# A change to a kernel

A Trainium2 kernel in raw Bass. Each change is traced through the code before it is run; then its result is given, and at the end why.

## The inputs

From the reference program:

~~~python
D_MODEL = 1024
BATCH = 1
SEQ = 256
DEPTH = 2
N_META = 16
GRID_W = 64
Q_BLOCK = 128
HEAD_DIM = 64
A_HEADS = D_MODEL // 256
A_VDIM = 2 * HEAD_DIM
B_HEADS = D_MODEL // 128
B_KV_HEADS = 2
C_HEADS = D_MODEL // 64
C_KV_HEADS = 2
WINDOW = 128
D_FF = 4 * D_MODEL
REL_BUCKETS = 32
REL_MAX_DIST = 128
REL_HEADS = A_HEADS + C_HEADS
ROPE_THETA = 10000.0
ROPE_AXIS_DIM = HEAD_DIM // 2
EPS = 1e-6
NEG_INF = -1e30
N_EVEN = (DEPTH + 1) // 2
N_ODD = DEPTH // 2
A_Q = A_HEADS * 2 * HEAD_DIM
A_K = A_HEADS * 2 * HEAD_DIM
A_V = A_HEADS * A_VDIM
B_Q = B_HEADS * HEAD_DIM
B_K = B_KV_HEADS * HEAD_DIM
B_V = B_KV_HEADS * HEAD_DIM
EVEN_SPLITS = (A_Q, A_Q + A_K, A_Q + A_K + A_V, A_Q + A_K + A_V + B_Q, A_Q + A_K + A_V + B_Q + B_K)
EVEN_IN = A_Q + A_K + A_V + B_Q + B_K + B_V
EVEN_MIX = A_HEADS * A_VDIM + B_HEADS * HEAD_DIM
C_Q = C_HEADS * HEAD_DIM
C_K = C_KV_HEADS * HEAD_DIM
ODD_SPLITS = (C_Q, C_Q + C_K)
ODD_IN = C_Q + 2 * C_K
ODD_MIX = C_HEADS * HEAD_DIM
def setup_inputs(seed=0):
    out = dict(first_inputs(seed))
    for name, value in second_inputs(seed + 1).items():
        if name != "x":
            out[name + "_2"] = value
    return out
def setup_inputs(seed=0):
    import zlib
    import numpy as np
    out = dict(_drawn_inputs(seed))
    spreads = {}
    factors = {'qk_norm': 2.93,
     'sinks': 8.0,
     'kv_norm_2': 4.58,
     'attn_norm_2': 8.0,
     'router_group_b_2': 6.098,
     'router_expert_b_2': 8.0}
    for name, (base, spread) in spreads.items():
        noise = np.random.default_rng([zlib.crc32(name.encode()), seed]).standard_normal(out[name].shape)
        drawn = base * np.exp(spread * noise) if base else spread * noise
        out[name] = __import__('jax').numpy.asarray(drawn.astype(out[name].dtype))
    for name, factor in factors.items():
        out[name] = (out[name] * factor).astype(out[name].dtype)
    return out
~~~

## The kernel

This version passes the check below. Parts that the changes do not touch are left out, as marked.

~~~python
import math
from contextlib import ExitStack
import numpy as np
import concourse.bass as bass
from concourse import mybir
F32 = mybir.dt.float32
F32R = mybir.dt.float32r
I32 = mybir.dt.int32
BF16 = mybir.dt.bfloat16
ALU = mybir.AluOpType
ACT = mybir.ActivationFunctionType
AX = mybir.AxisListType
P = 128
D = 1024
KC = D // P
META, REAL = 16, 256
T0 = META + REAL
# ... lines 18 to 21 left out
TILE = 4096
# ... lines 23 to 56 left out
NGAIN = 8 * len(GAINS) + 3
# ... lines 58 to 64 left out
def constants():
    f = np.float32
    c = np.zeros((P, NCONST), f)
    def put(name, a):
        c[:, CONST[name][0]:CONST[name][1]] = a
# ... lines 70 to 83 left out
    rows = np.concatenate([np.zeros(META), i // 64]).astype(f)
# ... lines 85 to 122 left out
    first, room = np.zeros(EXPERTS, f), np.zeros(EXPERTS, f)
    for at, (step, row, rows) in enumerate(list(FIXED_ROWS) + [RANK_ROWS[r] for r in BY_PLACE]):
        first[at], room[at] = P * step + row, rows
# ... lines 126 to 136 left out
def program(nc, A, out, dbg=None):
    ctx = ExitStack()
    def sb(name, shape, dt=F32):
        return ctx.enter_context(nc.sbuf_tensor(name, shape, dt))
    def sem(name):
        return ctx.enter_context(nc.semaphore(name))
    uses, last_on = {}, [None] * 8
    count = {"full": 0, "act": 0, "dve": 0, "sum": 0}
    def plan(key, by, *banks, drained=None, parts=1):
        before = {}
        for b in banks:
            if last_on[b]:
                e, n = last_on[b]
                before[e] = max(before.get(e, 0), n)
        count["full"] += parts
        if drained is None:
            count[by] += 1
            drained = count[by]
        assert key not in uses, key
        uses[key] = dict(full=count["full"], drained=drained, by=by, before=before, banks=banks)
        for b in banks:
            last_on[b] = (by, drained)
    turn = [0]
    quarters, quarter_of, read, segment_end = [], {}, [], {}
    def plan_quarter(name, j, q, full):
        quarter_of[name, j, q] = len(quarters)
        quarters.append((name, j, q))
        read.append(full)
    def plan_columns(name, n, by, per, j, q):
        plan_next((name, n), by, parts=per)
# ... lines 167 to 169 left out
    def plan_next(key, by, n=1, parts=1):
# ... lines 171 to 198 left out
    def plan_first_stage():
# ... lines 200 to 219 left out
        drained = {}
# ... lines 221 to 225 left out
        def put(key, *banks):
            by, n = drained[key]
            if not banks:
                banks = (6 + two[0] % 2,)
                two[0] += 1
            plan(key, by, *banks, drained=n)
# ... lines 232 to 236 left out
        def half(key, first):
# ... lines 238 to 299 left out
    def plan_window_stage():
# ... lines 301 to 313 left out
        drained = {}
# ... lines 315 to 319 left out
        def put(key, *banks):
            by, n = drained[key]
            if not banks:
                banks = (6 + two[0] % 2,)
                two[0] += 1
            plan(key, by, *banks, drained=n)
        def block(key, j, q, name="in1"):
# ... lines 327 to 354 left out
    def mlp_full(l, what, b, q, parts=0):
# ... lines 356 to 360 left out
    def mlp_full_any(l, what, b, q, parts=0):
# ... lines 362 to 388 left out
    for j in range(4):
        plan_next(("ret_v", j), "act", 2, parts=4)
        uses["ret_v", j]["quarter"] = len(quarters)
        for q in range(4):
            plan_quarter("ret_in", 4 + j, q, uses["ret_v", j]["full"] - 3 + q)
    for h in range(RET_H):
        plan_next(("ret_s", h), "dve")
    for n in range(8):
        plan_columns("ret_g", n, "dve", 2, 8 + n // 2, 2 * (n % 2))
        if 1 <= n <= RET_H:
            plan_next(("ret_sq", n - 1), "act")
        if n < RET_H:
            plan_next(("ret_o", n), "act", 2)
    turn[0] = 0
    for n in range(8):
        plan_columns("ret_out", n, "dve", 2, n // 2, 2 * (n % 2))
# ... lines 405 to 419 stand in the diff
            plan(("moe_acc", l, b), "dve", 4 + b)
        turn[0] = 0
    plan_moe(0)
    for n in range(4):
# ... lines 424 to 433 left out
    def plan_block_stage():
# ... lines 435 to 448 left out
        drained = {}
# ... lines 450 to 454 left out
        def put(key, *banks, parts=1):
            by, n = drained[key]
            if not banks:
                banks = (4 + four[0] % 4,)
                four[0] += 1
            plan(key, by, *banks, drained=n, parts=parts)
        def fill(key):
            if key[0] == "mv":
                put(key)
            elif key[0] == "mq":
                n = key[1]
                put(key, parts=2)
                for c in range(2):
                    plan_quarter("wq", n // 2, 2 * (n % 2) + c, count["full"] - 1 + c)
# ... lines 469 to 475 stand in the diff
            fill(key)
        put(("mqrot", 0))
        for s in range(HEADS2 + 3):
            if s < HEADS2:
# ... lines 480 to 488 left out
        for key in [("woa", 2), ("woa", 3)] + [("wo", n) for n in range(4)]:
# ... lines 490 to 497 left out
    for key in LOADS:
# ... lines 499 to 514 left out
        if key in PLAIN:
            return psum_full, uses[PLAIN[key]]["full"]
        return wl_ready, 1 + max(c for (name, j, q), c in quarter_of.items() if (name, j) == key)
    with nc.sbuf_tensor("ring", [P, SLOTS, TILE], F32) as ring:
# ... lines 519 to 523 left out
    gain = sb("gains_sb", [P, NGAIN])
    with nc.sbuf_tensor("in_tokens", [P, 5 * 512], F32) as in_tokens:
        pass
    hT = sb("hT", [P, KC, T0])
    xn = sb("xn", [P, KC, T0])
    SW = T0 + 1
    with nc.sbuf_tensor("ahead_a", [P, TILE], F32) as ahead_a:
        pass
    xh = sb("x_high", [P, KC, T0], F32R)
    with nc.sbuf_tensor("x_low", [P, KC, T0], F32R) as xl:
# ... lines 534 to 539 left out
    with nc.sbuf_tensor("before_hidden", [P, MLP_AT], F32):
        with nc.sbuf_tensor("hidden_high", [P, 2, 4, T0], F32R) as hh, \
             nc.sbuf_tensor("hidden_low", [P, 2, 4, T0], F32R) as hl:
            pass
    with nc.sbuf_tensor("before_low", [P, GATE_AT - 2 * KC * REAL], F32):
        with nc.sbuf_tensor("ret_low", [P, 2 * KC, REAL], F32R) as yl, \
             nc.sbuf_tensor("ret_high", [P, 2 * KC, REAL], F32R) as yh:
            pass
    EXPERT_AT = ARENA - 2048 - REAL
    AHEAD_AT = 0
    RANK_AT = AHEAD_AT + TILE + 6768
    with nc.sbuf_tensor("before_experts", [P, EXPERT_AT], F32):
        with nc.sbuf_tensor("results_high", [P, D], F32R) as yeh, \
             nc.sbuf_tensor("results_low", [P, D], F32R) as yel, \
             nc.sbuf_tensor("slot_token", [P, REAL], F32R) as oht:
            pass
    with nc.sbuf_tensor("before_rank", [P, RANK_AT], F32):
        with nc.sbuf_tensor("rank_weights", [P, 2, P], BF16) as rank_w, nc.sbuf_tensor("sel16", [P, 2, 16], BF16) as sel16:
# ... lines 558 to 561 left out
    def const(name, *dims):
        a = cst[:, CONST[name][0]:CONST[name][1]]
        return a.rearrange("p (a b) -> p a b", a=dims[0]) if dims else a
# ... lines 565 to 659 left out
    raw2 = area(8 * REAL, 8, REAL, at=AHEAD_AT + TILE)
# ... lines 661 to 699 left out
    after = area(4 * PAIRS, 4, PAIRS)
# ... lines 701 to 719 left out
    rw = [router[:, l, 0:160].rearrange("p (k n) -> p k n", k=8) for l in range(2)]
# ... lines 721 to 734 left out
    psum = ctx.enter_context(nc.psum_tensor("psum", [P, 8, 512], F32))
# ... lines 736 to 739 left out
    psum_full, act_drained, dve_drained = sem("psum_full"), sem("act_drained"), sem("dve_drained")
    folded = sem("folded")
    sum_full, sum_drained, r_ready = sem("sum_full"), sem("sum_drained"), sem("r_ready")
    drained = {"act": act_drained, "dve": dve_drained, "sum": sum_drained}
    pool_squared, gate_scaled, both_summed = sem("pool_squared"), sem("gate_scaled"), sem("both_summed")
    w_full = [sem(f"w_full{s}") for s in range(DENSE_SLOTS)]
    x_loaded, const_loaded, small_loaded = sem("x_loaded"), sem("const_loaded"), sem("small_loaded")
    oneh_loaded, tables_loaded, gains_loaded = sem("oneh_loaded"), sem("tables_loaded"), sem("gains_loaded")
    relrow_ready, relrow_saved, bias_a_loaded, bias_c_loaded = (sem("relrow_ready"), sem("relrow_saved"),
                                                               sem("bias_a_loaded"), sem("bias_c_loaded"))
    sq_ready, xn_ready, h_normed = sem("sq_ready"), sem("xn_ready"), sem("h_normed")
    dve_chain, act_chain = sem("dve_chain"), sem("act_chain")
    late_loaded, again_loaded, x_squared = sem("late_loaded"), sem("again_loaded"), sem("x_squared")
    headsq_ready, qk_normed, rope_done = sem("headsq_ready"), sem("qk_normed"), sem("rope_done")
    lam_exp, lam_prod, eps_set, zero_col = sem("lam_exp"), sem("lam_prod"), sem("eps_set"), sem("zero_col")
    max_ready, exp_done, probs_ready = sem("max_ready"), sem("exp_done"), sem("probs_ready")
    bias_masked, meta_saved, least = sem("bias_masked"), sem("meta_saved"), sem("least")
    subsq_ready, sub_done = sem("subsq_ready"), sem("sub_done")
    hid_ready, hh_ready, hl_ready = sem("hid_ready"), sem("hh_ready"), sem("hl_ready")
    wh_ready, wl_ready = sem("wh_ready"), sem("wl_ready")
    xh_ready, xl_ready = sem("xh_ready"), sem("xl_ready")
    ret_rot, ret_sT, ret_osq, ret_y = sem("ret_rot"), sem("ret_sT"), sem("ret_osq"), sem("ret_y")
    ret_scaled, gate_done = sem("ret_scaled"), sem("gate_done")
# ... lines 763 to 768 stand in the diff
    moe = [dict((n, sem(f"moe{l}_{n}")) for n in
                ("pe", "onehot", "xe_act", "xe_dve", "oht", "silu", "hidden", "turned", "y_high", "y_low",
                 "chain", "half", "four_gates", "kept"))
           for l in range(2)]
    moe_w = [[sem(f"moe{l}_w{s}") for s in range(SLOTS + 4)] for l in range(2)]
    moe_half = [{s: sem(f"moe{l}_half{s}") for s in (0, 3, 4, 5)} for l in range(2)]
    out_ready, out_saved = sem("out_ready"), sem("out_saved")
# ... lines 776 to 781 left out
    def from_moe(l):
        return lambda c: (dve_drained, uses["moe_acc", l, c // 2]["drained"])
# ... lines 784 to 801 left out
    split_base, a = {}, 0
    for name in SPLITS:
        split_base[name] = a
# ... lines 805 to 820 left out
        return 2 if key[0] in ("ret_qk", "ret_g", "ret_out", "mk", "mq") else 1
# ... lines 822 to 826 left out
    def _(sp):
        def load(key, extra=None):
# ... lines 829 to 833 left out
                    sp.wait_ge(*tile_free(t["after"]))
            sp.dma_start(ring[:, t["slot"], :], A["w_dense"][t["n"], :, :]).then_inc(w_full[t["slot"]], 16)
        late = CONST["decay"][0]
        def load_mlp(l):
# ... lines 838 to 844 left out
            with sp.Fori(1, FFB // 2) as i:
                for j in range(4):
                    sp.wait_ge(wl_ready, i * 16 + (MLP[l]["quarter"] + 4 * j + 4 - 16))
# ... lines 848 to 855 left out
        def load_experts(l):
            dense = uses["moe", l, "tiles"]
            def take_slot(s):
# ... lines 859 to 862 left out
                elif s == 7:
                    sp.wait_ge(*((rope_done, 14) if l else (xl_ready, split_base["ret"] + 16)))
# ... lines 865 to 880 left out
            sp.wait_ge(moe[l]["kept"], 1)
# ... lines 882 to 887 left out
            def half(s, src, x, done):
# ... lines 889 to 972 left out
        sp.dma_start(hT[:, :, :], A["x"][:, :, :]).then_inc(x_loaded, 16)
        sp.dma_start(gain[:, :], A["gains"][:, :]).then_inc(gains_loaded, 16)
        sp.dma_start(cst[:, 0:2 * P], A["constants"][:, 0:2 * P]).then_inc(const_loaded, 16)
        for key in LOADS:
# ... lines 977 to 997 left out
        for c in range(KC):
            sp.wait_ge(out_ready, c // 2 + 1)
            sp.dma_start(out[c * P:(c + 1) * P, :], hT[:, c, META:T0]).then_inc(out_saved, 16)
        sp.wait_ge(out_saved, 16 * KC)
    @block.gpsimd
    def _(pool):
        pool.wait_ge(x_loaded, 16)
        for c in range(KC):
            pool.tensor_tensor(xn[:, c, :], hT[:, c, :], hT[:, c, :], ALU.mult).then_inc(x_squared, 1)
# ... lines 1007 to 1054 left out
        def fold(i):
            c0, T, _, _ = NORMS[i]
            for x in range(2 if i == 5 else 1):
                part = squares2 if x else xn[:, :, c0:c0 + T]
# ... lines 1059 to 1062 left out
                        pool.wait_ge(folded, FOLDS[i] + 7 * x + c - 1)
                    pool.tensor_tensor(part[:, 0, :], part[:, 0, :], part[:, c, :], ALU.add).then_inc(folded, 1)
        fold(1)
        pool.wait_ge(dve_drained, uses["ob", 7]["drained"])
# ... lines 1067 to 1077 stand in the diff
            for e, n in uses[key]["before"].items():
                pe.wait_ge(drained[e], n)
            return psum[:, uses[key]["banks"][0], :] if len(uses[key].get("banks", [0])) == 1 else None
        def got(key):
            pe.wait_ge(drained[uses[key]["by"]], uses[key]["drained"])
# ... lines 1083 to 1086 left out
        def three(o, c, k, cols, high, low, start, stop):
            pe.matmul(o, wl[:, c % 4, cols], high, start=start, stop=False)
            pe.matmul(o, wh[:, c % 4, cols], low, start=False, stop=False)
            return pe.matmul(o, wh[:, c % 4, cols], high, start=False, stop=stop)
# ... lines 1091 to 1093 left out
        def columns(key, high, low, T, split=None, idle=0):
# ... lines 1095 to 1098 left out
            for c in range(per):
                pe.wait_ge(wl_ready, c0 + c + 1)
                for k in range(KC):
                    if split is not None and c == 0:
                        pe.wait_ge(xl_ready, split_base[split] + (k + 1))
# ... lines 1104 to 1106 left out
        def opening(split, blocks, one_bank, high, low):
            b = split_base[split]
            (o0, c0), (o1, c1) = blocks
            def product(o, c, part, k, x, start=False, stop=False):
                return pe.matmul(o, part[:, c % 4, k * P:(k + 1) * P], x[:, k, :], start=start, stop=stop,
                                 skip_group_check=True)
            pe.wait_ge(wl_ready, c0 + 1)
# ... lines 1114 to 1119 left out
            for k in range(KC):
                pe.wait_ge(xl_ready, b + (k + 1))
# ... lines 1122 to 1125 left out
            pe.wait_ge(wl_ready, c1 + 1)
# ... lines 1127 to 1129 left out
        def open_pair(key, high, low, split, idle=0):
# ... lines 1131 to 1134 left out
        def rows(key, w, first, n, x, a, b):
# ... lines 1136 to 1140 left out
        def sums(i, parts=(0,), whole=True):
# ... lines 1142 to 1157 left out
        def heads_square(n):
            o = take(("headsq", n))
            pe.wait_ge(headsq_ready, 1 if n == 4 else n + 2)
            pe.matmul(o[:, 0:T0], const("blk64"), xn[:, n, :], start=True, stop=True).then_inc(psum_full, 1)
# ... lines 1162 to 1227 left out
        for key, a, b in (("relrow_a", 0, 512), ("relrow_b", 512, NREL)):
# ... lines 1229 to 1333 left out
        xhr, xlr = xh[:, :, META:T0], xl[:, :, META:T0]
# ... lines 1335 to 1383 left out
        def half_product1(key, chunks, first, last):
            o = take(key) if first else psum[:, uses[key]["banks"][0], :]
            c0 = uses[key]["quarter"]
            pe.wait_ge(wl_ready, c0 + 1)
            for k in chunks:
                pe.wait_ge(xl_ready, split_base["att1"] + k + 1)
                for c in range(2):
# ... lines 1391 to 1393 left out
                    mm = pe.matmul(o[:, c * REAL:(c + 1) * REAL], wh[:, c0 % 4, w], xlr[:, k, :], start=False, stop=False,
                                   skip_group_check=True)
# ... lines 1396 to 1430 left out
        for j in range(4):
            take(("ret_v", j))
            b0, c0 = uses["ret_v", j]["banks"][0], uses["ret_v", j]["quarter"]
            for q in range(4):
                pe.wait_ge(wl_ready, c0 + q + 1)
# ... lines 1436 to 1459 left out
        def ret_values(h):
# ... lines 1461 to 1465 left out
            for c in range(4):
                o = psum[:, b0 + c // 2, REAL * (c % 2):REAL * (c % 2) + REAL]
                e = 512 * h + P * c
                pe.matmul(o, rv[:, 0, e:e + P], rs_[:, h, 0:REAL], start=True, stop=True)
                mm = pe.matmul(o[:, P:REAL], rv[:, 1, e:e + P], rs_[:, h, REAL:384],
                               start=False, stop=True, skip_group_check=True)
            mm.then_inc(psum_full, 1)
        for n in range(8):
            columns(("ret_g", n), xhr, xlr, REAL)
            if 1 <= n <= RET_H:
                ret_square(n - 1)
            if n < RET_H:
                ret_values(n)
# ... lines 1479 to 1492 stand in the diff
                pe.wait_ge(small_loaded, 48)
                take(("logit", 0))
                router_scores(0, (0, 1))
            if n == 7:
                router_scores(0, (2, 3))
            half = slice(8 * (n // 4), 8 * (n // 4) + 8)
            o = take(("ret_out", n))
            c0 = uses["ret_out", n]["quarter"]
            for c in range(2):
                pe.wait_ge(wl_ready, c0 + c + 1)
                for k in range(KC):
                    if n % 4 == 0 and c == 0 and k % 4 == 0:
                        pe.wait_ge(xl_ready, split_base["ret"] + 8 * (n // 4) + k + 4)
                    mm = three(o[:, c * REAL:(c + 1) * REAL], c0 + c, k, slice(k * P, (k + 1) * P), yh[:, half, :][:, k, :],
                               yl[:, half, :][:, k, :], k == 0, k == KC - 1)
                mm.then_inc(psum_full, 1)
                if n == 7 and c == 0:
# ... lines 1510 to 1528 stand in the diff
            before, ones = rank_w[:, 0, :], rank_w[:, 1, :]
            pe.matmul(o[:, 0:16], before, sel16[:, 0, :], start=True, stop=True)
            pe.matmul(o[:, 16:32], ones, sel16[:, 0, :], start=True, stop=False)
# ... lines 1532 to 1537 stand in the diff
                        mm = pe.matmul(psum[:, 4 + c // 2, REAL * (c % 2):REAL * (c % 2) + REAL],
                                       part[:, c * P:(c + 1) * P], oht[:, :], start=False, stop=done and high == 1,
                                       skip_group_check=True)
                    if done and c % 2:
                        mm.then_inc(psum_full, 1)
                return mm
            def gather(first=False):
                for c in range(KC):
                    for tt in range(2):
                        mm = pe.matmul(psum[:, c // 4, P * (c % 4):P * (c % 4) + P], xnat[:, tt, c * P:(c + 1) * P],
                                       oh[:, tt, :], start=(tt == 0), stop=(tt == 1))
                    if first and c == 3:
                        mm.then_inc(M["half"], 1)
                mm.then_inc(M["pe"], 5 if first else 1)
            HALVES = ((0, HALF, 0), (HALF, P, 1))
            WIDE = ((0, 32, 0), (32, 64, 0), (64, 96, 0), (96, P, 1))
            ALONE = ((0, P, 0),)
            SMALL = ((0, 32, 0), (32, 64, 1), (64, 96, 2), (96, P, 2))
            FOUR = ((0, 32, 0), (32, 64, 1), (64, 96, 2), (96, P, 3))
            def spread_over(ranges, w, per, bank, x_, k, cols, start, stop):
# ... lines 1558 to 1570 stand in the diff
                pe.matmul(o, const("ones"), dg[:, :, :, :].rearrange("p a b q -> p (a b q)"), start=True,
                          stop=True).then_inc(psum_full, 1)
                o = take(("slotw", l))
                pe.wait_ge(slotw_in, l + 1)
                for tt in range(2):
                    for kk in range(2):
                        mm = pe.matmul(o[:, 0:PAIRS], mdoh[:, 2 * tt + kk, :], cw[:, 2 * tt + kk, :],
                                       start=(tt + kk == 0), stop=(tt + kk == 2))
                mm.then_inc(psum_full, 1)
            def step(p, ranges, gates, ups, downs, first=False, split=False, downs_split=None, last=False):
                pe.wait_ge(M["xe_act"], p + 1)
                for g, tiles in enumerate((gates, ups)):
# ... lines 1583 to 1617 left out
                for x in range(8):
                    f, half = (x // 2, x % 2) if x < 4 or not last else (2 + x % 2, x // 2 - 2)
# ... lines 1620 to 1641 left out
            for half in range(2):
                pe.wait_ge(M["y_low"], extra + (STEPS + 1 + half))
# ... lines 1644 to 1662 left out
        def values2(j, tt):
            rows(("mv", j, tt), weights(("kv", 2 + j)), 0, 512, xn, META + tt * P, META + (tt + 1) * P)
        def half_product2(key, chunks):
            o = take(key)
            c0 = uses[key]["quarter"]
            pe.wait_ge(wl_ready, c0 + 1)
            for k in chunks:
                pe.wait_ge(xl_ready, split_base["moba"] + k + 1)
                for c in range(2):
                    w = slice(2 * P * (k % 4) + P * c, 2 * P * (k % 4) + P * c + P)
                    out_ = o[:, c * REAL:(c + 1) * REAL]
                    pe.matmul(out_, wl[:, c0 % 4, w], xhr[:, k, :], start=(k == chunks[0] and c == 0), stop=False,
                              skip_group_check=True)
                    pe.matmul(out_, wh[:, c0 % 4, w], xlr[:, k, :], start=False, stop=False, skip_group_check=True)
# ... lines 1677 to 1682 stand in the diff
        columns(("mq", 1), xhr, xlr, REAL)
        turned("mq", 0, mtmp[:, 0, :])
        for s in range(HEADS2 + 3):
            if s < HEADS2:
# ... lines 1687 to 1707 left out
            if s >= 3:
                g = s - 3
                o = take(("mpv", g))
                got(("mv", g // 4, 1))
                got(("mturn", g))
                pe.matmul(o[:, 0:REAL], mv[:, 0, g * P:g * P + P], mpT[:, g % 2, 0:REAL], start=True, stop=True)
                pe.matmul(o[:, P:REAL], mv[:, 1, g * P:g * P + P], mpT[:, g % 2, REAL:384], start=False, stop=True,
                          skip_group_check=True).then_inc(psum_full, 1)
        for n in (2, 3):
            half_product2(("woa", n), range(4))
        for n in range(4):
            if n == 2:
                take(("logit", 1))
# ... lines 1721 to 1727 stand in the diff
            pe.wait_ge(sq_ready, sq_base[10] + c // 2 + 1)
            mm = pe.matmul(o[:, 0:REAL], const("ones"), xn[:, c, META:T0], start=(c == 0), stop=(c == KC - 1))
        mm.then_inc(psum_full, 1)
    @block.scalar
    def _(act):
# ... lines 1733 to 1737 left out
        def full(key):
            act.wait_ge(psum_full, uses[key]["full"])
            b = uses[key]["banks"]
            return psum[:, b[0], :] if len(b) == 1 else psum[:, b[0]:b[0] + 2, :]
        def drain(key, dst, src, func=ACT.Copy, **kw):
# ... lines 1743 to 1760 left out
        def stay_ahead(key):
            split_weights(uses[key]["quarter"] + quarters_of(key) + AHEAD)
# ... lines 1763 to 1768 left out
        def spread(i, last_read, quarter):
            c0, T, g, src = NORMS[i]
            act.wait_ge(*last_read)
            for c in range(KC):
                act.wait_ge(*src(c))
                act.activation(xh[:, c, c0:c0 + T], hT[:, c, c0:c0 + T], ACT.Copy,
                               scale=gain[:, 8 * g + c:8 * g + c + 1]).then_inc(xh_ready, 1)
                if i in (2, 5):
                    act.activation(xn[:, c, c0:c0 + T], hT[:, c, c0:c0 + T], ACT.Square).then_inc(sq_ready, 1)
            for c in range(KC if i not in (2, 5) else 0):
                act.activation(xn[:, c, c0:c0 + T], hT[:, c, c0:c0 + T], ACT.Square).then_inc(sq_ready, 1)
            split_weights(quarter + AHEAD + 1)
            if i == 5:
                for c in range(KC):
                    act.activation(squares2[:, c, :], hT[:, c, c0:c0 + T], ACT.Square,
                                   scale=gain[:, 8 * 4 + c:8 * 4 + c + 1]).then_inc(sq_ready, 1)
# ... lines 1785 to 1793 left out
        for c in range(KC):
            act.activation(xh[:, c, :], hT[:, c, :], ACT.Copy, scale=gain[:, c:c + 1]).then_inc(xh_ready, 1)
# ... lines 1796 to 1799 left out
        def square_heads(n):
            act.wait_ge(dve_drained, uses[("qb", n) if n < 4 else ("kb", 0)]["drained"])
            act.activation(xn[:, n, :], qb[:, n, :] if n < 4 else kraw, ACT.Square).then_inc(headsq_ready, 1)
# ... lines 1803 to 1959 left out
        for s in range(N1 + 3):
# ... lines 1961 to 1972 left out
            for c in SPLIT1.get(s, ()):
                act.wait_ge(act_drained, uses["pv1", c]["drained"])
                act.wait_ge(psum_full, uses["qc", 7]["full"])
                act.activation(xh[:, c, META:T0], xn[:, c, META:T0], ACT.Copy).then_inc(xh_ready, 1)
# ... lines 1977 to 1983 left out
            if pv1(s) is not None:
                drain(("pv1", pv1(s)), xn[:, pv1(s), META:T0], lambda o: o[:, 0:REAL])
        act.wait_ge(act_drained, uses["pv1", 7]["drained"])
        act.activation(xh[:, 7, META:T0], xn[:, 7, META:T0], ACT.Copy).then_inc(xh_ready, 1)
# ... lines 1988 to 2006 left out
        def gated(g):
            act.wait_ge(ret_y, g + 1)
            for c in range(4 * g, 4 * g + 4):
                act.activation(yh[:, c, :], ro[:, c, :], ACT.Copy).then_inc(xh_ready, 1)
        for n in range(8):
# ... lines 2012 to 2017 left out
            if n < RET_H:
# ... lines 2019 to 2021 left out
                act.activation(rtmp, ro[:, 4 * n:4 * n + 4, :], ACT.Square).then_inc(ret_osq, 1)
# ... lines 2023 to 2029 left out
                gated(1)
        silu(7)
        stay_ahead(("ret_out", 0))
        gated(2)
# ... lines 2034 to 2044 stand in the diff
        def experts(l):
            M = moe[l]
            act.activation(warm, eps[:, 0:1], ACT.Sqrt)
            act.wait_ge(rtok_sq, 2 * l + 1)
            act.activation(rtok, rtok, ACT.Sqrt).then_inc(rtok_sq, 1)
            act.wait_ge(rtok_ready, l + 1)
            for n in range(4):
                drain(("nat", l, n), xnat[:, n // 2, 512 * (n % 2):512 * (n % 2) + 512], lambda o: o,
# ... lines 2053 to 2061 left out
            act.wait_ge(M["half"], 1)
            act.activation(xe[:, 0:4, :], psum[:, 0, :].rearrange("p (c s) -> p c s", c=4), ACT.Copy).then_inc(M["xe_act"], 1)
            act.wait_ge(M["pe"], 5)
            act.activation(xe[:, 4:8, :], psum[:, 1, :].rearrange("p (c s) -> p c s", c=4), ACT.Copy).then_inc(M["xe_dve"], 1)
            act.wait_ge(route_ready, l + 1)
            extra = act.value_load(pairs_i[0:1, 0:1], min_val=0, max_val=PAIRS - STEPS)
            def hidden(p):
                act.wait_ge(M["pe"], p * 6 + 6)
                act.activation(sg, psum[:, 0, :], ACT.Silu).then_inc(M["silu"], 1)
# ... lines 2071 to 2080 left out
            for half in range(2):
                act.wait_ge(M["pe"], extra * 6 + (6 * STEPS + 4 + half))
# ... lines 2083 to 2097 left out
        for c in range(KC):
            act.activation(xh[:, c, META:T0], hT[:, c, META:T0], ACT.Copy,
                           scale=gain[:, 8 * 8 + c:8 * 8 + c + 1]).then_inc(xh_ready, 1)
# ... lines 2101 to 2107 left out
        for tt in range(2):
            fill_drained(("mv", 0, tt))
# ... lines 2110 to 2112 left out
        for s in range(HEADS2 + 3):
# ... lines 2114 to 2121 left out
            for c in SPLIT2.get(s, ()):
                act.wait_ge(act_drained, uses["mpv", c]["drained"])
                act.wait_ge(psum_full, uses["mq", 3]["full"])
                act.activation(xh[:, c, META:T0], xn[:, c, META:T0], ACT.Copy).then_inc(xh_ready, 1)
# ... lines 2126 to 2129 left out
            if s >= 3:
                drain(("mpv", s - 3), xn[:, s - 3, META:T0], lambda o: o[:, 0:REAL])
        act.wait_ge(act_drained, uses["mpv", 7]["drained"])
        act.activation(xh[:, 7, META:T0], xn[:, 7, META:T0], ACT.Copy).then_inc(xh_ready, 1)
# ... lines 2134 to 2137 left out
        for b in range(4):
            o = full(("moe_acc", 1, b))
            act.activation(xn[:, 2 * b:2 * b + 2, META:T0], o.rearrange("p (c t) -> p c t", c=2), ACT.Square).then_inc(sq_ready, 1)
# ... lines 2141 to 2143 left out
    def _(v):
# ... lines 2145 to 2156 left out
        def split_weights(upto):
            while done[0] < min(upto, segment_end[segment[0]]):
# ... lines 2159 to 2161 left out
                v.tensor_tensor(split_view(wl, (name, j), c), quarter_view((name, j), q),
                                split_view(wh, (name, j), c).bitcast(F32), ALU.subtract).then_inc(wl_ready, 1)
                done[0] += 1
        def stay_ahead(key):
            split_weights(uses[key]["quarter"] + quarters_of(key) + AHEAD)
        def low(name, c, src, high, dst):
            v.wait_ge(xh_ready, split_base[name] + c + 1)
            v.tensor_tensor(dst[:, c, :], src[:, c, :], high[:, c, :].bitcast(F32), ALU.subtract).then_inc(xl_ready, 1)
# ... lines 2170 to 2449 left out
        for c in range(KC):
            v.wait_ge(xh_ready, split_base["norm5"] + c + 1)
            v.scalar_tensor_tensor(out=xl[:, c, META:T0], in0=hT[:, c, META:T0], scalar=gain45[:, c:c + 1],
                                   in1=xh[:, c, META:T0].bitcast(F32), op0=ALU.mult, op1=ALU.subtract).then_inc(xl_ready, 1)
# ... lines 2454 to 2536 left out
        stay_ahead(("ret_out", 0))
        gate(3)
        lows(2)
        lows(3)
        def router_input(key, l, c):
            v.wait_ge(dve_drained, uses[key]["drained"])
# ... lines 2543 to 2552 stand in the diff
        def experts(l):
            M = moe[l]
            v.tensor_copy(rank_w[:, 0, :], const("before"))
            v.tensor_copy(rank_w[:, 1, :], const("ones")).then_inc(rank_w_ready, 1)
            v.memset(more[:, 0:1], 0.0)
            v.tensor_copy(places[:, :, 0:FIXED], const("given", 3)[:, :, 0:FIXED])
            v.wait_ge(small_loaded, 48)
            o = full(("logit", l))
# ... lines 2561 to 2564 left out
            for tt in range(2):
# ... lines 2566 to 2568 left out
            v.wait_ge(dve_drained, uses["logit", l]["drained"])
# ... lines 2570 to 2592 left out
            rank = o[:, 0:32].rearrange("p (a b) -> p a b", a=2)
# ... lines 2594 to 2642 left out
            v.tensor_tensor(dg, const("ident").unsqueeze(1).unsqueeze(1).to_broadcast([P, 2, 2, P]),
                            gp.rearrange("p t k -> p k t").unsqueeze(3).to_broadcast([P, 2, 2, P]),
                            ALU.mult).then_inc(rows_in, 1)
# ... lines 2646 to 2672 left out
            v.tensor_copy(rowp, full(("rows", l)).rearrange("p (k t) -> p k t", k=2)).then_inc(dve_drained, 1)
            v.wait_ge(dve_drained, uses["rows", l]["drained"])
            v.tensor_copy(swt, full(("slotw", l))[:, 0:PAIRS]).then_inc(dve_drained, 1)
            v.wait_ge(dve_drained, uses["slotw", l]["drained"])
# ... lines 2677 to 2697 left out
            def gathered():
                v.tensor_copy(xe[:, 4:8, :], psum[:, 1, :].rearrange("p (c s) -> p c s", c=4)).then_inc(M["xe_dve"], 1)
# ... lines 2700 to 2702 left out
            def hidden(p):
# ... lines 2704 to 2707 left out
                v.tensor_tensor(hs, sg, psum[:, 1, :], ALU.mult).then_inc(M["hidden"], 1)
# ... lines 2709 to 2726 left out
            for half in range(2):
                n = slice(512 * half, 512 * half + 512)
                v.wait_ge(M["y_high"], extra + (STEPS + half))
# ... lines 2730 to 2732 left out
        for b in range(4):
            v.tensor_copy(hT[:, 2 * b:2 * b + 2, META:T0],
                          full(("moe_acc", 0, b)).rearrange("p (c t) -> p c t", c=2)).then_inc(dve_drained, 1)
# ... lines 2736 to 2768 left out
        for s in range(HEADS2 + 3):
# ... lines 2770 to 2784 left out
            for c in SPLIT2.get(s, ()):
                low("moba", c, xn[:, :, META:T0], xh[:, :, META:T0], xl[:, :, META:T0])
# ... lines 2787 to 2789 left out
        low("moba", 7, xn[:, :, META:T0], xh[:, :, META:T0], xl[:, :, META:T0])
        for n in (2, 3):
            stay_ahead(("woa", n))
            residual(("woa", n), 2 * n, 2, REAL, META)
# ... lines 2794 to 2799 stand in the diff
        g = 8 * 10
        for b in range(4):
            v.wait_ge(sq_ready, sq_base[10] + b + 1)
            v.tensor_tensor(hT[:, 2 * b:2 * b + 2, META:T0], full(("moe_acc", 1, b)).rearrange("p (c t) -> p c t", c=2),
                            gain[:, g + 2 * b:g + 2 * b + 2].unsqueeze(2).to_broadcast([P, 2, REAL]), ALU.mult)
        drained_by_act(("norm", 10))
        link(v.reciprocal(rms[:, 1, 0:REAL], rms[:, 0, 0:REAL]))
        for b in range(4):
            two = hT[:, 2 * b:2 * b + 2, META:T0]
# ... lines 2809 to 2877 left out
~~~

## The check

Each version is built for the chip and then run in the instruction-level simulator with its race detector on. The run must end, and the outputs must be finite and agree with the reference within bounds. A version can fail by a data race, a semaphore race, a deadlock, NaN or inf, wrong values, a read of memory that it has not written, or a refusal by the build. The simulator fills memory that was never written with NaN and refuses most reads of bytes that still belong to an earlier tile. The race detector takes semaphore waits and drains, with what follows from them, as order. Queue order serves between TensorE's matmuls and transposes, except in the row-tile case below; on another engine it does not order a compute instruction's write after an earlier compute instruction's read, whatever the distance. It also counts as data races, when nothing orders them, two engines on one PSUM bank and 32-partition quadrant, reads included; two matmuls from different row tiles of one tiling mode into one bank and quadrant; and two Pool instructions in which different Q7 cores both read or both write the same 16 partitions, the cores being counted from each operand's start partition. A wait on an engine's compute instruction covers its earlier compute instructions. Most reads of SBUF or PSUM bytes last written under another tensor's name are refused, padding included.

## Change 1, to the kernel above

~~~diff
--- before.py
+++ after.py
@@ -405,15 +405,15 @@
     def plan_moe(l):
         segment_end[l] = len(quarters)
         plan(("logit", l), "dve", 2)
-        for n in range(4):
-            plan(("nat", l, n), "act", 4 + n)
-        plan(("rank", l), "dve", 3)
+        for n, b in enumerate((0, 1, 3, 0)):
+            plan(("nat", l, n), "act", b)
+        plan(("rank", l), "dve", 2)
         uses["gather", l] = dict(before={}, banks=(0, 1))
         for b in (0, 1):
             e, n = last_on[b]
             uses["gather", l]["before"][e] = max(uses["gather", l]["before"].get(e, 0), n)
-        plan(("rows", l), "dve", 2)
-        plan(("slotw", l), "dve", 3)
+        plan(("rows", l), "dve", 3)
+        plan(("slotw", l), "dve", 2)
         uses["moe", l, "entry"] = dict(before={e: max(n for f, n in last_on if f == e) for e in
                                                {x[0] for x in last_on}})
         for b in range(4):
@@ -469,7 +469,7 @@
                 uses[key]["quarter"] = len(quarters) - 2
             else:
                 n = key[1]
-                put(key)
+                put(key, parts=2 if key == ("wo", 3) else 1)
                 plan_quarter("wo", n // 2, n % 2 + (2 if key[0] == "wo" else 0), count["full"])
                 uses[key]["quarter"] = len(quarters) - 1
         for key in (("mv", 0, 0), ("mv", 0, 1), ("mq", 0), ("mq", 1)):
@@ -763,6 +763,7 @@
     mmax, mexp, mprob = sem("mmax"), sem("mexp"), sem("mprob")
     raw_ready, raw_squared, rtok_sq, rtok_ready = sem("raw_ready"), sem("raw_squared"), sem("rtok_sq"), sem("rtok_ready")
     rank_w_ready = sem("rank_w_ready")
+    tail_summed, raw_folded = sem("tail_summed"), sem("raw_folded")
     gexp_in, gexp, eexp_in, eexp = sem("gexp_in"), sem("gexp"), sem("eexp_in"), sem("eexp")
     sel_ready, route_ready, item_ready = sem("sel_ready"), sem("route_ready"), sem("item_ready")
     rows_in, slotw_in = sem("rows_in"), sem("slotw_in")
@@ -1067,11 +1068,19 @@
         src = bass.AP(A["scratch"].tensor, A_HEADS * NREL, [[1, P], [NREL, C_HEADS], [1, TW]])
         pool.dma_start(bias_c, src).then_inc(bias_c_loaded, 16)
         squares(0)
+        def fold_raw(l):
+            for c in range(1, 6):
+                pool.wait_ge(raw_squared, 5 * l + c // 2 + 1)
+                if c >= 2:
+                    pool.wait_ge(raw_folded, 5 * l + c - 1)
+                pool.tensor_tensor(raw2[:, 0, :], raw2[:, 0, :], raw2[:, c, :], ALU.add).then_inc(raw_folded, 1)
         fold(2)
         fold(3)
         squares(1)
         fold(5)
+        fold_raw(0)
         fold(7)
+        fold_raw(1)
     @block.tensor
     def _(pe):
         def take(key):
@@ -1479,14 +1488,20 @@
         def router_scores(l, chunks):
             o = psum[:, uses["logit", l]["banks"][0], :]
             for c in chunks:
-                pe.wait_ge(raw_squared, 4 * l + c // 2 + 1)
                 pe.wait_ge(raw_ready, 8 * l + c + 1)
                 for tt in range(2):
                     t = slice(META + tt * P, META + (tt + 1) * P)
-                    pe.matmul(o[:, 40 + tt:41 + tt], raw2[:, c, tt * P:(tt + 1) * P], const("ones")[:, 0:1],
-                              start=(c == 0 and tt == 0), stop=(c == KC - 1), skip_group_check=True)
-                    mm = pe.matmul(o[:, 20 * tt:20 * tt + 20], xn[:, c, t], rw[l][:, c, :], start=False,
-                                   stop=(c == KC - 1), skip_group_check=True)
+                    pe.matmul(o[:, 20 * tt:20 * tt + 20], xn[:, c, t], rw[l][:, c, :], start=(c == 0 and tt == 0),
+                              stop=(c == KC - 1), skip_group_check=True)
+        def router_sums(l, c):
+            o = psum[:, uses["logit", l]["banks"][0], :]
+            if c == 0:
+                pe.wait_ge(raw_folded, 5 * (l + 1))
+            else:
+                pe.wait_ge(raw_squared, 5 * l + c - 2)
+            for tt in range(2):
+                mm = pe.matmul(o[:, 40 + tt:41 + tt], raw2[:, c, tt * P:(tt + 1) * P], const("ones")[:, 0:1],
+                               start=False, stop=(c == KC - 1), skip_group_check=True)
             return mm
         for n in range(8):
             if n == 6:
@@ -1510,19 +1525,25 @@
                     router_scores(0, (4, 5))
         def experts(l):
             M = moe[l]
-            router_scores(l, range(4 if l else 6, KC)).then_inc(psum_full, 1)
+            router_scores(l, (6,))
+            router_sums(l, 0)
+            router_sums(l, 6)
+            router_scores(l, (7,))
+            router_sums(l, 7).then_inc(psum_full, 1)
+            def keep_tokens(b):
+                take(("moe_acc", l, b))
+                return pe.matmul(psum[:, 4 + b, :].rearrange("p (c t) -> p c t", c=2), const("ident"),
+                                 hT[:, 2 * b:2 * b + 2, META:T0], start=True, stop=True)
             for n in range(4):
+                if n == 3:
+                    keep_tokens(0)
+                    keep_tokens(1)
                 o = take(("nat", l, n))
                 tt, fh = n // 2, n % 2
                 for c in range(4):
                     mm = pe.transpose(o[:, c * P:(c + 1) * P], xn[:, 4 * fh + c, META + tt * P:META + (tt + 1) * P],
                                       const("ident"))
                 mm.then_inc(psum_full, 1)
-            def keep_tokens(b):
-                got(("nat", l, b))
-                return pe.matmul(psum[:, 4 + b, :].rearrange("p (c t) -> p c t", c=2), const("ident"),
-                                 hT[:, 2 * b:2 * b + 2, META:T0], start=True, stop=True)
-            keep_tokens(0)
             o = take(("rank", l))
             pe.wait_ge(rank_w_ready, l + 1)
             pe.wait_ge(sel_ready, l + 1)
@@ -1532,6 +1553,8 @@
             pe.matmul(o[:, 16:32], before, sel16[:, 1, :], start=False, stop=True)
             pe.matmul(o[:, 32:48], ones, sel16[:, 0, :], start=True, stop=False)
             pe.matmul(o[:, 32:48], ones, sel16[:, 1, :], start=False, stop=True).then_inc(psum_full, 1)
+            keep_tokens(2)
+            keep_tokens(3).then_inc(M["kept"], 1)
             def scatter(done=False, chunks=range(KC)):
                 for c in chunks:
                     for high, part in enumerate((yel, yeh)):
@@ -1558,13 +1581,10 @@
                 for a, b, x in ranges:
                     mm = pe.matmul(psum[a:b, bank, :], x_[:, k, a:b], chunk(w[x], per, k, cols), start=start, stop=stop)
                 return mm
-            keep_tokens(1)
-            keep_tokens(2)
             take(("gather", l))
             got(("nat", l, 3))
             pe.wait_ge(M["onehot"], 1)
             gather(True)
-            keep_tokens(3).then_inc(M["kept"], 1)
             def late_routing():
                 o = take(("rows", l))
                 pe.wait_ge(rows_in, l + 1)
@@ -1677,6 +1697,19 @@
                     mm = pe.matmul(out_, wh[:, c0 % 4, w], xhr[:, k, :], start=False, stop=(k == chunks[-1]),
                                    skip_group_check=True)
             mm.then_inc(psum_full, 1)
+        def last_output2(key, chunks):
+            o = take(key)
+            c0 = uses[key]["quarter"]
+            pe.wait_ge(wl_ready, c0 + 1)
+            pe.wait_ge(xl_ready, split_base["moba"] + chunks[-1] + 1)
+            for c in range(2):
+                for k in chunks:
+                    a = 2 * P * (k % 4) + P * c
+                    mm = three(o[:, c * REAL:(c + 1) * REAL], c0, k, slice(a, a + P), xhr[:, k, :], xlr[:, k, :],
+                               k == chunks[0], k == chunks[-1])
+                mm.then_inc(psum_full, 1)
+                if c == 0:
+                    router_scores(1, (4, 5))
         for tt in range(2):
             values2(0, tt)
         open_pair(("mq", 0), xhr, xlr, "xq")
@@ -1721,7 +1754,9 @@
                 router_scores(1, (0, 1))
             if n == 3:
                 router_scores(1, (2, 3))
-            half_product2(("wo", n), range(4, KC))
+                last_output2(("wo", 3), range(4, KC))
+            else:
+                half_product2(("wo", n), range(4, KC))
         experts(1)
         o = take(("norm", 10))
         for c in range(KC):
@@ -2034,11 +2069,16 @@
         stay_ahead(("ret_out", 1))
         gated(3)
         def router_squares(name, first):
-            for n in range(4):
+            for n in range(3):
                 stay_ahead((name, first + n))
                 act.wait_ge(dve_drained, uses[name, first + n]["drained"])
                 act.activation(raw2[:, 2 * n:2 * n + 2, :], hT[:, 2 * n:2 * n + 2, META:T0],
                                ACT.Square).then_inc(raw_squared, 1)
+            stay_ahead((name, first + 3))
+            act.wait_ge(tail_summed, 2 if name == "wo" else 1)
+            act.activation(raw2[:, 6, :], hT[:, 6, META:T0], ACT.Square).then_inc(raw_squared, 1)
+            act.wait_ge(dve_drained, uses[name, first + 3]["drained"])
+            act.activation(raw2[:, 7, :], hT[:, 7, META:T0], ACT.Square).then_inc(raw_squared, 1)
         for n in range(4):
             stay_ahead(("ret_out", n))
         router_squares("ret_out", 4)
@@ -2543,10 +2583,26 @@
             for x in (c, c + 1):
                 g = 8 * [6, 9][l] + x
                 v.tensor_scalar(xn[:, x, META:T0], hT[:, x, META:T0], gain[:, g:g + 1], None, ALU.mult).then_inc(raw_ready, 1)
+        def last_residual(key, l):
+            def scaled_input(c):
+                g = 8 * [6, 9][l] + c
+                v.tensor_scalar(xn[:, c, META:T0], hT[:, c, META:T0], gain[:, g:g + 1], None, ALU.mult).then_inc(raw_ready, 1)
+            o = psum[:, uses[key]["banks"][0], :]
+            v.wait_ge(psum_full, uses[key]["full"] - 1)
+            v.tensor_tensor(hT[:, 6, META:T0], hT[:, 6, META:T0], o[:, 0:REAL], ALU.add).then_inc(tail_summed, 1)
+            v.wait_ge(tail_summed, l + 1)
+            scaled_input(6)
+            v.wait_ge(psum_full, uses[key]["full"])
+            v.tensor_tensor(hT[:, 7, META:T0], hT[:, 7, META:T0], o[:, REAL:512], ALU.add).then_inc(dve_drained, 1)
+            v.wait_ge(dve_drained, uses[key]["drained"])
+            scaled_input(7)
         for n in range(8):
             stay_ahead(("ret_out", n))
             if n >= 4:
                 v.wait_ge(dve_drained, uses["ret_out", n - 4]["drained"])
+            if n == 7:
+                last_residual(("ret_out", 7), 0)
+                continue
             residual(("ret_out", n), 2 * (n % 4), 2, REAL, META)
             if n >= 4:
                 router_input(("ret_out", n), 0, 2 * (n - 4))
@@ -2794,6 +2850,9 @@
         for n in range(4):
             stay_ahead(("wo", n))
             v.wait_ge(dve_drained, uses["woa", n]["drained"])
+            if n == 3:
+                last_residual(("wo", 3), 1)
+                continue
             residual(("wo", n), 2 * n, 2, REAL, META)
             router_input(("wo", n), 1, 2 * n)
         experts(1)
~~~

### Trace

1. The diff in order.
- `plan_moe`: nat moves from banks 4–7 to 0, 1, 3, 0; rank goes to 2, rows to 3, slotw to 2.
- `fill`: `("wo", 3)` gets `parts=2`.
- New semaphores `tail_summed` and `raw_folded`.
- Pool: `fold_raw(l)` sums raw2 chunks 1..5 into chunk 0.
- PE: `router_scores` loses the square sums, and `router_sums` covers raw2 chunks 0, 6, 7.
- PE `experts`: new order of scores and sums; `keep_tokens` uses `take(("moe_acc", l, b))` and moves earlier; `kept` now fires before the gather.
- PE: `last_output2` for `("wo", 3)`, two column halves, each with a psum_full increment.
- ACT: `router_squares` gives 5 increments per layer.
- DVE: `last_residual` for `("ret_out", 7)` and `("wo", 3)`.

2. Bank plan. nat 0 is in bank 0 and nat 3 in bank 0 again. `plan` records `last_on[0] = ("act", drained of nat 0)`, so `take(("nat", l, 3))` waits for nat 0's ACT drain. ACT drains n = 0..3 in order and needs nothing from nat 3 for nat 0. Rank in bank 2 follows logit, drained by DVE; rows in bank 3 follows nat 2; slotw in bank 2 follows rank. `take` waits on each. No cycle appears.

3. Does the order of psum_full increments still match the plan? Plan order is logit, nat 0..3, rank, rows, slotw, moe_acc. PE increments: logit at `router_sums(l, 7)`, then four nats, then rank, with rows and slotw in late_routing. `keep_tokens` does not increment psum_full. The counts agree.

4. `keep_tokens` reads hT chunks 2b and 2b+1. Is the newest hT ordered before it? The PE has waited `raw_ready` 8l+7 and 8l+8 in `router_scores`. `scaled_input(7)` follows `v.wait_ge(dve_drained, uses[key]["drained"])`, so the hT chunk 7 write is complete. The banks 4+b are covered by `take` through the last drain of those banks. That closes it.

5. Square counts. ACT per layer: n = 0, 1, 2 give 5l+1..5l+3, chunk 6 gives 5l+4, chunk 7 gives 5l+5. `fold_raw`: c=1 waits 5l+1, c=2 and 3 wait 5l+2, c=4 and 5 wait 5l+3. Each in-place add after the first waits `raw_folded` 5l+c-1: at c=2 this is 5l+1, and at c=5 it is 5l+4. The Pool chain is ordered. `router_sums`: c=0 waits 5(l+1); c=6 waits 5l+4; c=7 waits 5l+5. All agree. Operands are SBUF, legal for Pool.

6. Accumulation flags in the logit bank. The first matmul issued is c=0, tt=0 with start=True, into columns 0:20. As the Trainium skill's PSUM page states, that clears the written bits of the whole 2 KiB bank on the quadrants it writes, and later matmuls without it overwrite where the bit is clear. Columns 20:40 and 40:42 then start fresh with start=False. Values hold: chunk 0 carries 0..5, plus 6 and 7, a full sum of eight.

7. `("wo", 3)` count: parts=2, and `last_output2` increments after c=0 and after c=1. `plan_quarter` uses `count["full"]`, the second one, so the weights are released after the last read. `last_residual` waits `full - 1` and then `full`. ret_out already plans `parts=per` = 2 and increments once per c. Counts are right.

8. Which memory does `last_residual` read at `full - 1`? `o = psum[:, uses[key]["banks"][0], :]`, then `v.tensor_tensor(hT[:, 6, ...], hT[:, 6, ...], o[:, 0:REAL], ALU.add)`. That is a DVE read of columns 0:256 of one bank, over all 128 partitions. The PE's second part for the same key writes `o[:, c * REAL:(c + 1) * REAL]` with c=1: columns 256:512. 512 fp32 are 2048 bytes, exactly one bank, and `plan_columns` calls `plan_next` with its default `n=1`, one bank. Columns are disjoint, but bank and all four quadrants are the same.

9. Does anything hold the PE's c=1 products until the DVE has read the first half? For ret_out n=7 the PE goes: c=0 products, psum_full increment, `router_scores(0, (4, 5))`, then `pe.wait_ge(wl_ready, c0 + 2)`, then c=1 products. The scores wait `raw_ready` up to 6, which DVE raises in `router_input(("ret_out", 6), ...)`, before `last_residual` starts. `wl_ready` for this quarter comes from `stay_ahead(("ret_out", 7))` or an earlier `stay_ahead`, called on DVE before `last_residual`. The `xl_ready` wait applies only at `n % 4 == 0`. `tail_summed` is waited on by ACT and DVE only. The first PE wait that follows the chunk 6 read is `raw_ready` 7 in `router_scores(l, (6,))` inside `experts`, after all c=1 products.

10. In the other direction, DVE waits only `full - 1` before this read; `full` comes after it. So the read of columns 0:256 and the PE writes of columns 256:512 have no order either way. The Trainium skill's PSUM page says a PE write and a VectorE read of one bank and quadrant collide even at disjoint columns, and the check counts that as a data race.

11. `("wo", 3)` repeats it: after c=0, `router_scores(1, (4, 5))` waits `raw_ready` 14, raised in `router_input(("wo", 2), ...)`, before the early read. The c=1 products of `last_output2` contain no further wait. `put(key, parts=2 ...)` with no banks gives one bank, `4 + four[0] % 4`.

12. `kept` used to follow the gather and now precedes it. SP waits `kept` and then issues loads in left-out lines, so whether a load lands on something the gather reads cannot be decided here.

13. Weighing: counts, flags and waits hold, and no deadlock or wrong value shows. The early half read against the PE's second half in one bank is unordered on every schedule, first at ret_out 7 in layer 0, before the experts. The forecast is a data race on a PSUM bank.

Verdict before the run: it fails with a data race (chance of passing: 6 in 100).

### Result

The version failed with a data race.

~~~text
PsumBankConflict: PSUM bank conflict (core 0): DVE READ(psum) and the earlier PE WRITE(psum) both use PSUM bank 7, partitions 0-31, and nothing orders them: the earlier instruction is PE instruction #5975 and engine DVE is only synchronized with PE instructions through #5959.
Prior Instruction I-8060 :  PE Matmult out=[dt.float32@psum_set+3840:[[4096, 128], [1, 256]]] in=[dt.float32r@ret_high_set+2816:[[4096, 128], [1, 256]], dt.float32r@weight_high_set+3456:[[4096, 128], [1, 128]]] start_tensor_calc=False stop_tensor_calc=False tile_size=(128, 128) tile_position=(0, 0) 
Current Instruction I-15001 : DVE TensorTensor wait:S[psum_full]>=411 out=[dt.float32@hT_set+1648:[[2176, 128], [1, 256]]] in=[dt.float32@hT_set+1648:[[2176, 128], [1, 256]], dt.float32@psum_set+3584:[[4096, 128], [1, 256]]] op=AluOpType.add  update:S[tail_summed]++1
~~~

## Trying a fix

Steps 8 to 11 found it: DVE I-15001 at `psum_full`>=411 reads bank 7 while PE I-8060, #5975, writes its columns from 256; DVE is synchronized only through #5959. Each second half, `wo` 3 included, needs another bank; waiting for `full` would lose the early half.

~~~diff
--- before.py
+++ after.py
@@ -403,4 +403,5 @@
     for n in range(8):
         plan_columns("ret_out", n, "dve", 2, n // 2, 2 * (n % 2))
+    plan(("tail", 0), "dve", uses["ret_out", 6]["banks"][0], drained=uses["ret_out", 7]["drained"], parts=0)
     def plan_moe(l):
         segment_end[l] = len(quarters)
@@ -471,4 +472,6 @@
                 n = key[1]
                 put(key, parts=2 if key == ("wo", 3) else 1)
+                if key == ("wo", 3):
+                    plan(("tail", 1), "dve", uses["wo", 2]["banks"][0], drained=uses[key]["drained"], parts=0)
                 plan_quarter("wo", n // 2, n % 2 + (2 if key[0] == "wo" else 0), count["full"])
                 uses[key]["quarter"] = len(quarters) - 1
@@ -1524,4 +1527,5 @@
                 if n == 7 and c == 0:
                     router_scores(0, (4, 5))
+                    o = take(("tail", 0))
         def experts(l):
             M = moe[l]
@@ -1711,4 +1715,5 @@
                 if c == 0:
                     router_scores(1, (4, 5))
+                    o = take(("tail", 1))
         for tt in range(2):
             values2(0, tt)
@@ -2594,5 +2599,6 @@
             scaled_input(6)
             v.wait_ge(psum_full, uses[key]["full"])
-            v.tensor_tensor(hT[:, 7, META:T0], hT[:, 7, META:T0], o[:, REAL:512], ALU.add).then_inc(dve_drained, 1)
+            v.tensor_tensor(hT[:, 7, META:T0], hT[:, 7, META:T0], psum[:, uses["tail", l]["banks"][0], REAL:512],
+                            ALU.add).then_inc(dve_drained, 1)
             v.wait_ge(dve_drained, uses[key]["drained"])
             scaled_input(7)
~~~

The second half goes to the preceding product's bank, whose drain `take` awaits and the scores' `raw_ready` wait already implies, so no cycle arises. `parts=0` and the given `drained` leave every count unchanged, and `last_on` makes the later `moe_acc` wait for the tail. The risk is a second fault hidden by the first: the earlier `kept` or the swapped `rows` and `slotw` banks, which depend on left-out lines. A pass is more likely than not. Chance of passing: 77 in 100.

The patched version passed the check.

The run confirms that separate banks remove the conflict, and nothing else fails in the simulator; the patched version was not run on a chip. The patch cures the fault and gives up no part of the change: chunk 6 is still read at `full - 1`. The `("wo", 3)` hunks were not tested alone. That layer 0's `moe_acc` follows the tail through `last_on` rests on the left-out `plan_next`, which picks the bank.

## Why change 1 failed

The deciding rule is that a PE write and a VectorE read may not meet in one bank × 32-partition quadrant, even at disjoint columns. It comes from the Trainium skill's PSUM page, which measured wrong reads and error 1004 when such accesses overlap, so a chip would be harmed whenever they do. Before the change chunks 6 and 7 went through `residual`, whose left-out body likely waited for the whole key.

The trace in hindsight. Steps 8 to 10 decided it and hold. In step 9, "comes from `stay_ahead(("ret_out", 7))`" rests on the left-out value of `AHEAD`; an earlier split would leave the finding unchanged. Step 12's doubt rested on left-out load lines; the patched version keeps the early `kept` and passes, which closes it for the simulator. Step 11's second place had the same pattern, but no run shows it failing; the patch mends it as well.

To carry over. When a change lets another engine read one half of a PSUM tile before the matmuls of the other half finish, check that the two accesses lie in different banks or in different 32-partition quadrants, or that a wait orders them; different columns alone are not enough.
